# YOCO decoder: gated linear attention, then stick-breaking attention with shared keys

A Trainium2 kernel in Tile, and a series of changes to it. Each change is traced through the code, then its result is given.

The kernel runs a gated linear attention layer over four groups of 512 tokens, then a stick-breaking attention layer over eight head pairs and the same four groups, and writes a normalised output. The projections and the attention products of layer 1 are made on the PE from high and low F32R parts, with weight blocks going through `wraw` and `wsp`, activations through `act`, `m4` and `m2`, and sums in the PSUM pools `pl`, `pz` and `pw`. Python generators interleave the work: in layer 0 `play` visits the side generators at each yield of the main one, each with its own delay and interval, and in layer 1 `go` paces the projections against the attention steps. The PE keeps program order through `manual_schedule`, while Tile schedules the other engines (apart from ACT, DVE and SP inside `start`), places the semaphores and hands out slots at first writes. Most token results that later phases read pass through DRAM tiles such as `xn_d`, `x1_d` and `og_d`.

## The inputs

The reference program's inputs, by name, type and shape:

~~~text
x: float32 [1, 2048, 1024]
c: float32 [1, 1024]
norm_gain: float32 [2, 1024]
w_ada: float32 [2, 1024, 3072]
b_ada: float32 [2, 3072]
gla_w_in: float32 [1, 1024, 3088]
gla_w_gk2: float32 [1, 16, 512]
gla_b_gk: float32 [1, 512]
gla_o_gain: float32 [1, 256]
gla_w_out: float32 [1, 1024, 1024]
kv_gain: float32 [1024]
kv_w_ada: float32 [1024, 2048]
kv_b_ada: float32 [2048]
w_kv: float32 [1024, 2048]
sb_w_in: float32 [1, 1024, 2048]
sb_w_out: float32 [1, 1024, 1024]
final_gain: float32 [1024]
~~~

## The kernel

This version passes the check below.

~~~python
from contextlib import ExitStack, nullcontext
import numpy as np
import concourse.bass as bass
import concourse.tile as tile
from concourse import mybir
from concourse._compat import with_exitstack
F32 = mybir.dt.float32
F32R = mybir.dt.float32r
AF = mybir.ActivationFunctionType
ALU = mybir.AluOpType
PSUM = bass.MemoryType.PSUM
DRAM = bass.MemoryType.DRAM
P = 128
D = 1024
KT = D // P
SEQ = 2048
TG = 512
NG = SEQ // TG
GH = 4
GV = 256
SBP = 8
EPS = 1e-6
GAINS = (("norm_gain", 16), ("kv_gain", 8), ("final_gain", 8), ("o_gain", 2))
VECS = GAINS + (("c", 8), ("b_ada", 48), ("kv_b_ada", 16), ("b_gk", 4))
GN = 16.0
QS = 128.0 ** -0.5
SCALE_B = 64.0 ** -0.5
@with_exitstack
def yoco_kernel(ctx: ExitStack, tc: tile.TileContext, I: dict, O: dict):
    nc = tc.nc
    cpool = ctx.enter_context(tc.tile_pool(name="cpool", bufs=1))
    act = ctx.enter_context(tc.tile_pool(name="act", bufs=12))
    wraw = ctx.enter_context(tc.tile_pool(name="wraw", bufs=3))
    wsp = ctx.enter_context(tc.tile_pool(name="wsp", bufs=10))
    m4 = ctx.enter_context(tc.tile_pool(name="m4", bufs=14))
    m2 = ctx.enter_context(tc.tile_pool(name="m2", bufs=22))
    pl = ctx.enter_context(tc.tile_pool(name="pl", bufs=4, space=PSUM))
    pz = ctx.enter_context(tc.tile_pool(name="pz", bufs=2, space=PSUM))
    pw = ctx.enter_context(tc.tile_pool(name="pw", bufs=2, space=PSUM))
    po = pl
    dram = ctx.enter_context(tc.tile_pool(name="dram", bufs=1, space=DRAM))
    def t2(name, dt=F32):
        return m2.tile([P, TG], dt, tag="m2", name=name)
    def t4(name, shape, dt=F32):
        return m4.tile(shape, dt, tag="m4", name=name)
    def tact(name):
        return act.tile([P, 2, TG], F32R, tag="act", name=name)
    def bank(pool, name):
        return pool.tile([P, 512], F32, tag=pool.name, name=name)
    PE, ACT, DVE = mybir.EngineType.PE, mybir.EngineType.Activation, mybir.EngineType.DVE
    ctx.enter_context(tc.manual_schedule(engines={PE}))
    ident = cpool.tile([P, P], F32, tag="ident", name="ident")
    nc.gpsimd.memset(ident, 1.0)
    nc.gpsimd.affine_select(ident, ident, pattern=[[-1, P]], compare_op=ALU.is_equal,
                            fill=0.0, base=0, channel_multiplier=1)
    mean_d = cpool.tile([P, P], F32, tag="mean_d", name="mean_d")
    nc.vector.memset(mean_d, 1.0 / D)
    mean_v = cpool.tile([P, P], F32, tag="mean_v", name="mean_v")
    nc.vector.memset(mean_v, 1.0 / GV)
    ones = cpool.tile([P, 1], F32, tag="ones", name="ones")
    nc.vector.memset(ones, 1.0)
    epsc = cpool.tile([P, 1], F32, tag="epsc", name="epsc")
    nc.vector.memset(epsc, EPS)
    vecs = cpool.tile([P, sum(n for _, n in VECS)], F32, tag="vecs", name="vecs")
    nc.sync.dma_start(vecs, I["vecs"])
    off, V = 0, {}
    for name, n in VECS:
        V[name] = vecs[:, off:off + n]
        off += n
    gains = vecs[:, 0:sum(n for _, n in GAINS)]
    nc.vector.tensor_scalar(gains, gains, -0.5, None, op0=ALU.mult)
    c_col, b_ada, norm_gain = V["c"], V["b_ada"], V["norm_gain"]
    kv_b_ada, kv_gain, final_gain = V["kv_b_ada"], V["kv_gain"], V["final_gain"]
    b_gk, o_gain = V["b_gk"], V["o_gain"]
    s_col = cpool.tile([P, KT], F32, tag="s_col", name="s_col")
    nc.scalar.activation(s_col, c_col, AF.Sigmoid)
    nc.vector.tensor_tensor(s_col, s_col, c_col, op=ALU.mult)
    mods = {}
    def load_half(name, src, hf):
        raw = wraw.tile([P, 4, 256], F32, tag="wraw", name=f"wr_{name}_{hf}")
        nc.sync.dma_start(raw, src[:, 4 * hf:4 * hf + 4, :])
        hi = wsp.tile([P, 4, 256], F32R, tag="wsp", name=f"wh_{name}_{hf}")
        lo = wsp.tile([P, 4, 256], F32R, tag="wsp", name=f"wl_{name}_{hf}")
        return raw, hi, lo
    def load_split(name, src):
        out = []
        for hf in range(2):
            raw, hi, lo = load_half(name, src, hf)
            nc.scalar.activation(hi, raw, AF.Copy)
            nc.vector.tensor_tensor(lo, raw, hi.bitcast(F32), op=ALU.subtract)
            out += [(hi[:, j], lo[:, j]) for j in range(4)]
        return out
    def load_scaled(name, src, out, a):
        for hf in range(2):
            raw, hi, lo = load_half(name, src, hf)
            out += [(hi[:, j], lo[:, j]) for j in range(4)]
            for j in range(4):
                kt = 4 * hf + j
                s = a[:, kt:kt + 1]
                with relaxed(100):
                    nc.scalar.activation(hi[:, j], raw[:, j], AF.Copy, scale=s)
                    nc.vector.scalar_tensor_tensor(lo[:, j], raw[:, j], s, hi[:, j].bitcast(F32),
                                                 op0=ALU.mult, op1=ALU.subtract)
                yield
    def mm3(out, w, blk, x, order=range(KT), first=True, last=True):
        end = len(order) - 1
        for i, kt in enumerate(order):
            hi, lo = w[kt]
            hi = hi[:, blk * P:(blk + 1) * P]
            lo = lo[:, blk * P:(blk + 1) * P]
            nc.tensor.matmul(out, hi, x[kt][0], start=first and i == 0, stop=False)
            nc.tensor.matmul(out, hi, x[kt][1], start=False, stop=False)
            nc.tensor.matmul(out, lo, x[kt][0], start=False, stop=last and i == end)
            yield
    def urgent():
        return tc.high_priority(offset=1000)
    def relaxed(n):
        return tc.high_priority(offset=-n) if n else nullcontext()
    def result(gen):
        while True:
            try:
                next(gen)
            except StopIteration as e:
                return e.value
    def run(gen):
        for _ in gen:
            pass
    def chain(*gens):
        for x in gens:
            yield from x
    def pause(n):
        for _ in range(n):
            yield
    def weave(main, *sides):
        for i, _ in enumerate(main):
            for gen, start, every in sides:
                if i >= start and (i - start) % every == 0:
                    next(gen, None)
    class Sumsq:
        def __init__(self, name, n=TG, later=0):
            self.name, self.n, self.acc = name, n, t2(f"ss_{name}")[:, 0:n]
            self.count, self.later = 0, later
        def add(self, x):
            i, self.count = self.count, self.count + 1
            with relaxed(self.later):
                if i == 0:
                    nc.scalar.activation(self.acc, x, AF.Square)
                else:
                    s = t2(f"sq_{self.name}_{i}")[:, 0:self.n]
                    nc.scalar.activation(s, x, AF.Square)
                    nc.vector.tensor_tensor(self.acc, self.acc, s, op=ALU.add)
    def sumsq_steps(name, xs, later=0):
        ss = Sumsq(name, later=later)
        for x in xs:
            ss.add(x)
            yield
        return ss.acc
    def rstd(name, sq, mean, n=TG):
        ms = bank(po, f"ms_{name}")[:, 0:n]
        sq = sq if isinstance(sq, list) else [sq]
        for i, x in enumerate(sq):
            nc.tensor.matmul(ms, mean, x, start=i == 0, stop=i == len(sq) - 1)
        r = t2(f"r_{name}")[:, 0:n]
        q = t2(f"rq_{name}")[:, 0:n]
        nc.scalar.activation(r, ms, AF.Ln, bias=epsc)
        nc.scalar.activation(r, r, AF.Exp, scale=-0.5)
        nc.scalar.activation(q, r, AF.Square)
        nc.vector.scalar_tensor_tensor(q, ms, epsc, q, op0=ALU.add, op1=ALU.mult)
        nc.vector.scalar_tensor_tensor(r, q, -3.0, r, op0=ALU.add, op1=ALU.mult)
        return r
    def split(hi, lo, src):
        nc.scalar.activation(hi, src, AF.Copy)
        nc.vector.tensor_tensor(lo, src, hi.bitcast(F32), op=ALU.subtract)
        return hi, lo
    def ada_rows(name, w, j, pool):
        acc = t4(f"aa_{name}_{j}", [P, D])
        for kt in range(KT):
            raw = pool.tile([P, D], F32, tag=pool.name, name=f"wa_{name}_{j}_{kt}")
            nc.sync.dma_start(raw, w[kt * P:(kt + 1) * P, j * D:(j + 1) * D])
            s = s_col[:, kt:kt + 1]
            if kt == 0:
                nc.vector.tensor_scalar(acc, raw, s, None, op0=ALU.mult)
            else:
                nc.vector.scalar_tensor_tensor(acc, raw, s, acc, op0=ALU.mult, op1=ALU.add)
            yield
        return acc
    def ada_sum(pc, acc):
        for f in range(8):
            nc.tensor.matmul(pc[:, f:f + 1], acc[:, f * P:(f + 1) * P], ones, start=True, stop=True)
    def new_cond(name, n):
        mods[name] = cpool.tile([P, 8 * n], F32, tag=f"cond_{name}", name=f"cond_{name}")
        return mods[name]
    def ada(name, w, b, j0, n):
        cond = new_cond(name, n)
        for j in range(n):
            acc = yield from ada_rows(name, w, j0 + j, wraw)
            for _ in range(3):
                yield
            pc = bank(po, f"pc_{name}_{j}")
            ada_sum(pc, acc)
            nc.vector.tensor_tensor(cond[:, 8 * j:8 * j + 8], pc[:, 0:8],
                                    b[:, 8 * (j0 + j):8 * (j0 + j) + 8], op=ALU.add)
            yield
    def modulation(name, gain, cond):
        a = cpool.tile([P, KT], F32, tag=f"a_{name}", name=f"a_{name}")
        nc.vector.scalar_tensor_tensor(a, cond[:, 8:16], 1.0, gain, op0=ALU.add, op1=ALU.mult)
        return a, cond[:, 0:8]
    x1_d = [dram.tile([P, KT, TG], F32, tag=f"x1_{g}", name=f"x1_{g}") for g in range(NG)]
    xn_d = [dram.tile([P, KT, 2, TG], F32, tag=f"xn_{g}", name=f"xn_{g}") for g in range(NG)]
    og_d = [dram.tile([P, SBP, TG], F32, tag=f"og_{g}", name=f"og_{g}") for g in range(NG)]
    def load_x(g, i, name="x"):
        t = t4(f"{name}_{g}_{i}", [P, 2, TG])
        nc.sync.dma_start(t, I["x"][g][:, 2 * i:2 * i + 2, :])
        return [t[:, 0], t[:, 1]]
    def normed_in(T):
        r = rstd(f"x{T.g}", T.ss, mean_d)
        yield
        yield
        for i in range(4):
            xs = load_x(T.g, i, "xx")
            for j in range(2):
                modulate(T, 2 * i + j, xs[j], r)
                yield
    def new_h(g, kt):
        name = f"h_{g}_{kt}"
        return tact(name) if kt < 4 else t4(name, [P, 2, TG], F32R)
    def modulate(T, kt, src, r):
        a, b = mods["l0m"]
        h = new_h(T.g, kt)
        xn = t2(f"xn_{T.g}_{kt}")
        nc.vector.tensor_tensor(xn, src, r, op=ALU.mult)
        nc.scalar.activation(xn, xn, AF.Identity, bias=b[:, kt:kt + 1], scale=a[:, kt:kt + 1])
        T.hs.append(split(h[:, 0], h[:, 1], xn))
    def start():
        T = start_group(0)
        w = I["w_ada"][0]
        rows = [ada_rows("l0", w, j, act) for j in range(2)]
        xs, sq = [], []
        for i in range(4):
            xs += load_x(0, i)
            for kt in (2 * i, 2 * i + 1):
                sq.append(t2(f"sq_x0_{kt}"))
                nc.scalar.activation(sq[kt], xs[kt], AF.Square)
        for _ in range(6):
            next(rows[0])
        r = rstd("x0", sq, mean_d)
        cond, pcs = new_cond("l0", 2), []
        for j in range(2):
            acc = result(rows[j])
            if j:
                gate_weights()
                ahead.append(next(blocks))
            pcs.append(bank(po, f"pc_l0_{j}"))
            ada_sum(pcs[j], acc)
        for j in range(2):
            cols = slice(8 * j, 8 * j + 8)
            nc.vector.tensor_tensor(cond[:, cols], pcs[j][:, 0:8], b_ada[:, cols], op=ALU.add)
        a, b = mods["l0m"] = modulation("l0", norm_gain[:, 0:8], cond)
        def scaled(kt):
            h = new_h(0, kt)
            xn = t2(f"xn_0_{kt}")
            nc.vector.scalar_tensor_tensor(xn, xs[kt], a[:, kt:kt + 1], r, op0=ALU.mult, op1=ALU.mult)
            nc.scalar.activation(h[:, 0], xn, AF.Identity, bias=b[:, kt:kt + 1])
            return h, xn
        ready = [scaled(0)]
        for kt in range(KT):
            if kt + 1 < KT:
                ready.append(scaled(kt + 1))
            h, xn = ready[kt]
            nc.vector.scalar_tensor_tensor(h[:, 1], xn, b[:, kt:kt + 1], h[:, 0].bitcast(F32),
                                           op0=ALU.add, op1=ALU.subtract)
            T.hs.append((h[:, 0], h[:, 1]))
        return T
    masks = cpool.tile([P, 2, TG], mybir.dt.bfloat16, tag="masks", name="masks")
    nc.gpsimd.memset(masks, 1.0)
    nc.gpsimd.memset(masks[:, 0].rearrange("p (c t) -> p c t", t=64)[:, :, 0:1], 0.0)
    nc.gpsimd.memset(masks[:, 1].rearrange("p (c t) -> p c t", t=128)[:, :, 0:1], 0.0)
    states = [t4(f"state{i}", [P, GH, GV]) for i in range(2)]
    nc.gpsimd.memset(states[0], 0.0)
    lrw = cpool.tile([P, KT, 32], F32R, tag="lrw", name="lrw")
    gk2 = cpool.tile([96, 512], F32R, tag="gk2", name="gk2")
    def gate_weights():
        raw = m2.tile([P, KT, 16], F32, tag="m2", name="lrw_raw")
        nc.sync.dma_start(raw, I["w_lr"])
        raw2 = m2.tile([96, 512], F32, tag="m2", name="gk2_raw")
        nc.sync.dma_start(raw2, I["w_gk2"])
        with urgent():
            nc.scalar.activation(lrw[:, :, 0:16], raw, AF.Copy)
            nc.vector.tensor_tensor(lrw[:, :, 16:32], raw, lrw[:, :, 0:16].bitcast(F32), op=ALU.subtract)
            nc.scalar.activation(gk2, raw2, AF.Copy)
            nc.vector.tensor_tensor(gk2[64:96], raw2[64:96], gk2[64:96].bitcast(F32), op=ALU.subtract)
    def gate_low_rank(T):
        pr = bank(po, f"plr_{T.g}")
        for kt in range(KT):
            nc.tensor.matmul(pr[0:32], lrw[:, kt], T.hs[kt][0], start=kt == 0, stop=False)
            nc.tensor.matmul(pr[0:32], lrw[:, kt], T.hs[kt][1], start=False, stop=kt == KT - 1)
            yield
        T.lr = t2(f"lr_{T.g}", F32R)
        with urgent():
            hi, lo, again = T.lr[0:32], T.lr[32:64], T.lr[64:96]
            nc.scalar.activation(hi, pr[0:32], AF.Copy)
            nc.scalar.activation(again, pr[0:32], AF.Copy)
            nc.vector.tensor_tensor(lo, pr[0:32], hi.bitcast(F32), op=ALU.subtract)
    def gate(T, h):
        n = f"{T.g}_{h}"
        u = bank(po, f"u_{n}")
        nc.tensor.matmul(u, gk2[:, h * P:(h + 1) * P], T.lr[0:96], start=True, stop=True)
        bg = b_gk[:, h:h + 1]
        gk = t2(f"gk_{n}")
        e = t2(f"e_{n}")
        nc.vector.tensor_scalar(gk, u, bg, 0.0, op0=ALU.add, op1=ALU.min)
        nc.scalar.activation(e, u, AF.Abs, bias=bg)
        nc.scalar.activation(e, e, AF.Exp, scale=-1.0)
        nc.scalar.activation(e, e, AF.Ln, bias=1.0)
        nc.vector.tensor_tensor(gk, gk, e, op=ALU.subtract)
        b64 = e
        b128 = t2(f"b128_{n}")
        b64c = b64.rearrange("p (c t) -> p c t", t=64)
        b128c = b128.rearrange("p (c t) -> p c t", t=128)
        nc.vector.tensor_tensor_scan(b64, masks[:, 0], gk, 0.0, ALU.mult, ALU.add)
        nc.vector.tensor_tensor_scan(b128, masks[:, 1], gk, 0.0, ALU.mult, ALU.add)
        bl = m2.tile([P, 8], F32, tag="bl", name=f"bl_{n}", bufs=2)
        nc.vector.tensor_scalar(bl[:, 0:4], b128c[:, :, 127], 1.0 / GN, None, op0=ALU.mult)
        nc.vector.tensor_scalar(bl[:, 4:8], b64c[:, 0::2, 63], 1.0 / GN, None, op0=ALU.mult)
        G = Piece()
        G.ke, G.kf, G.kn, G.qe, G.qf = gk, t2(f"kf_{n}"), t2(f"kn_{n}"), b64, b128
        nc.scalar.activation(G.ke, b64, AF.Exp, scale=-1.0 / GN)
        for s in range(4):
            nc.scalar.activation(G.kf[:, s * P:(s + 1) * P], b128[:, s * P:(s + 1) * P], AF.Exp,
                                 bias=bl[:, s:s + 1], scale=-1.0 / GN)
            nc.scalar.activation(G.kn[:, s * 64:(s + 1) * 64], b64c[:, 2 * s, :], AF.Exp,
                                 bias=bl[:, 4 + s:5 + s], scale=-1.0 / GN)
        nc.scalar.activation(G.qe, b64, AF.Exp, scale=1.0 / GN)
        nc.scalar.activation(G.qf, b128, AF.Exp, scale=1.0 / GN)
        G.dec = m2.tile([P, 4], F32, tag="dec", name=f"dec_{n}", bufs=3)
        nc.scalar.activation(G.dec, bl[:, 0:4], AF.Exp)
        T.G[h] = G
    def qkv(T, h):
        n = f"{T.g}_{h}"
        wv = next_weight()
        v = t4(f"v_{n}", [P, 4, GV])
        for half in range(2):
            pv = bank(pl, f"pv_{n}_{half}")
            steps = [(kt, s) for s in range(2) for kt in range(KT)]
            if T.g == h == half == 0:
                steps.sort()
            for i, (kt, s) in enumerate(steps):
                o = pv[:, s * GV:(s + 1) * GV]
                hi, lo = wv[kt]
                t0 = (2 * half + s) * P
                xh, xl = T.hs[kt][0][:, t0:t0 + P], T.hs[kt][1][:, t0:t0 + P]
                nc.tensor.matmul(o, xh, hi, start=i == 0, stop=False)
                nc.tensor.matmul(o, xh, lo, start=False, stop=False)
                nc.tensor.matmul(o, xl, hi, start=False, stop=i == len(steps) - 1)
                if i % 2:
                    yield
            with urgent():
                nc.scalar.activation(v[:, 2 * half:2 * half + 2], pv, AF.Copy)
        wkq = next_weight()
        G = T.G[h]
        G.v = v
        pk = bank(pl, f"pk_{n}")
        yield from mm3(pk, wkq, 0, T.hs)
        with urgent():
            nc.vector.tensor_tensor(G.ke, pk, G.ke, op=ALU.mult)
            kn = G.kn[:, 0:256].rearrange("p (c t) -> p c t", t=64)
            nc.vector.tensor_tensor(kn, pk.rearrange("p (c t) -> p c t", t=64)[:, 0::2, :], kn, op=ALU.mult)
            nc.vector.tensor_tensor(G.kf, pk, G.kf, op=ALU.mult)
        pq = bank(pl, f"pq_{n}")
        yield from mm3(pq, wkq, 1, T.hs)
        with urgent():
            nc.vector.scalar_tensor_tensor(G.qe, pq, QS, G.qe, op0=ALU.mult, op1=ALU.mult)
            nc.vector.scalar_tensor_tensor(G.qf, pq, QS, G.qf, op0=ALU.mult, op1=ALU.mult)
    def gla(T, h):
        n = f"{T.g}_{h}"
        G = T.G.pop(h)
        psc = bank(pw, f"psc_{n}")
        for s in range(4):
            c0 = s * P
            nc.tensor.matmul(psc[:, c0:c0 + P], G.ke[:, c0:c0 + P], G.qe[:, c0:c0 + P], start=True, stop=True)
            nc.tensor.matmul(psc[0:64, c0 + 64:c0 + P], G.kn[:, s * 64:(s + 1) * 64],
                             G.qe[:, c0 + 64:c0 + P], start=True, stop=True)
            yield
        sc = t2(f"sc_{n}")
        with urgent():
            nc.scalar.activation(sc, psc, AF.Copy)
        sc3 = sc.rearrange("p (c t) -> p c t", t=P)
        nc.gpsimd.affine_select(sc3, sc3, pattern=[[0, 4], [1, P]], compare_op=ALU.is_ge,
                                fill=0.0, base=0, channel_multiplier=-1)
        pkt = bank(pw, f"pkt_{n}")
        for s in range(4):
            nc.tensor.transpose(pkt[:, s * P:(s + 1) * P], G.kf[:, s * P:(s + 1) * P], ident)
        kft = t2(f"kft_{n}")
        with urgent():
            nc.vector.tensor_copy(kft, pkt)
        for _ in range(6):
            yield
        pos = [bank(pz, f"po_{n}_{v2}") for v2 in range(2)]
        old, new = states[T.g % 2][:, h], states[(T.g + 1) % 2][:, h]
        part = t4(f"st_{n}", [P, 3, GV])
        st = [old] + [part[:, i] for i in range(3)] + [new]
        for s in range(4):
            cols = slice(s * P, (s + 1) * P)
            for v2 in range(2):
                nc.tensor.matmul(pos[v2][:, cols], G.v[:, s, v2 * P:(v2 + 1) * P], sc[:, cols],
                                 start=s == 0, stop=False)
            if s % 2 == 0:
                pst = bank(pw, f"pst_{n}_{s}")
            inc = [pst[:, i * GV:(i + 1) * GV] for i in range(2)]
            nc.tensor.matmul(inc[s % 2], kft[:, cols], G.v[:, s], start=True, stop=True)
            if s % 2:
                with urgent():
                    for i in range(2):
                        j = s - 1 + i
                        nc.vector.scalar_tensor_tensor(st[j + 1], st[j], G.dec[:, j:j + 1], inc[i],
                                                       op0=ALU.mult, op1=ALU.add)
            yield
        for _ in range(8):
            yield
        for s in range(4):
            cols = slice(s * P, (s + 1) * P)
            for v2 in range(2):
                nc.tensor.matmul(pos[v2][:, cols], st[s][:, v2 * P:(v2 + 1) * P], G.qf[:, cols],
                                 start=False, stop=s == 3)
            yield
        with urgent():
            ss = result(sumsq_steps(f"o{n}", pos))
        for _ in range(5):
            yield
        r = rstd(f"o{n}", ss, mean_v)
        on = t4(f"on_{n}", [P, 2, TG])
        for v2 in range(2):
            nc.vector.scalar_tensor_tensor(on[:, v2], pos[v2], o_gain[:, v2:v2 + 1], r,
                                           op0=ALU.mult, op1=ALU.mult)
        T.on[h] = on
        yield
    def out_gate(T, h):
        n = f"{T.g}_{h}"
        wg = next_weight()
        for v2 in range(2):
            pg = bank(pl, f"pg_{n}_{v2}")
            yield from mm3(pg, wg, v2, T.hs)
            sg = t2(f"sg_{n}_{v2}")
            nc.scalar.activation(sg, pg, AF.Sigmoid)
            nc.vector.tensor_tensor(sg, pg, sg, op=ALU.mult)
            T.sg[h, v2] = sg
    def gated(T, h):
        on = T.on.pop(h)
        for v2 in range(2):
            sg = T.sg.pop((h, v2))
            nc.vector.tensor_tensor(sg, on[:, v2], sg, op=ALU.mult)
            og = tact(f"og_{T.g}_{h}_{v2}")
            T.og.append(split(og[:, 0], og[:, 1], sg))
    def out_proj(T):
        g = T.g
        gt = mods["g0"]
        T.x1 = []
        for fp in range(4):
            w = next_weight()
            x1 = t4(f"x1_{g}_{fp}", [P, 2, TG])
            nc.sync.dma_start(x1, I["x"][g][:, 2 * fp:2 * fp + 2, :])
            py = [bank(pl, f"py_{g}_{2 * fp + j}") for j in range(2)]
            for hf in range(2) if fp == 0 else ():
                for j in range(2):
                    yield from mm3(py[j], w, j, T.og, range(4 * hf, 4 * hf + 4), hf == 0, hf == 1)
            for j in range(2):
                f = 2 * fp + j
                if fp:
                    yield from mm3(py[j], w, j, T.og)
                with relaxed(100):
                    nc.vector.scalar_tensor_tensor(x1[:, j], py[j], gt[:, f:f + 1], x1[:, j],
                                                 op0=ALU.mult, op1=ALU.add)
                T.x1.append(x1[:, j])
            nc.sync.dma_start(x1_d[g][:, 2 * fp:2 * fp + 2, :], x1)
    def normed_out(T):
        g = T.g
        ss = yield from sumsq_steps(f"y{g}", T.x1, 100)
        for _ in range(10):
            yield
        r = rstd(f"y{g}", ss, mean_d)
        for f in range(KT):
            nc.vector.tensor_tensor(T.x1[f], T.x1[f], r, op=ALU.mult)
            xn = tact(f"x1n_{g}_{f}")
            split(xn[:, 0], xn[:, 1], T.x1[f])
            nc.sync.dma_start(xn_d[g][:, f], xn.bitcast(F32))
            yield
    class Piece:
        pass
    def start_group(g):
        T = Piece()
        T.g, T.hs, T.G, T.on, T.sg, T.og = g, [], {}, {}, {}, []
        return T
    def squares_in(T):
        T.ss = yield from sumsq_steps(f"x{T.g}", (x for i in range(4) for x in load_x(T.g, i)))
    def call(f, *a):
        f(*a)
        yield
    def weight_blocks():
        for g in range(NG):
            seq = [("v", 0), ("kq", 0), ("v", 1), ("kq", 1), ("v", 2), ("kq", 2), ("g", 0),
                   ("v", 3), ("kq", 3), ("g", 1), ("g", 2), ("g", 3)] + [("out0", i) for i in range(4)]
            for kind, i in seq:
                yield load_split(f"{kind}{g}_{i}", I["w_" + kind][i])
    blocks = weight_blocks()
    ahead = []
    def next_weight():
        if not ahead:
            ahead.append(next(blocks))
        w = ahead.pop()
        n = next(blocks, None)
        if n is not None:
            ahead.append(n)
        return w
    sides = []
    def spawn(gen, delay=0, every=1):
        sides.append([gen, delay, every])
        return gen
    def play(main):
        for _ in main:
            for f in list(sides):
                if f[1] > 0:
                    f[1] -= 1
                else:
                    f[1] = f[2] - 1
                    try:
                        next(f[0])
                    except StopIteration:
                        sides.remove(f)
    def heads(T):
        for h in range(GH):
            while T.ready <= h:
                yield
            yield from gla(T, h)
    def gates(T):
        for h in range(GH):
            while h not in T.on or (h, 1) not in T.sg:
                yield
            gated(T, h)
            yield
    def is_ready(T):
        T.ready += 1
        yield
    biases = cpool.tile([P, 4 * SBP], F32, tag="biases", name="biases")
    def bias_sums(i):
        which, m = (("w_kv", "kvm"), ("w_qg", "l1m"))[i]
        b = mods[m][1]
        def total(p, acc):
            pb = bank(po, f"pb_{i}_{p}")[:, 0:2 * P]
            for j in range(2):
                nc.tensor.transpose(pb[:, j * P:(j + 1) * P], acc[:, j * P:(j + 1) * P], ident)
            at = 4 * p + 2 * i
            nc.vector.tensor_reduce(biases[:, at:at + 2], pb.rearrange("p (j t) -> p j t", j=2),
                                    axis=mybir.AxisListType.X, op=ALU.add)
        def load(p, hf):
            raw = wsp.tile([P, 4, 256], F32R, tag="wsp", name=f"wb_{i}_{p}_{hf}").bitcast(F32)
            nc.sync.dma_start(raw, I[which][p][:, 4 * hf:4 * hf + 4, :])
            return raw
        seq = [(p, hf) for p in range(SBP) for hf in range(2)]
        raw, before = load(*seq[0]), None
        for n, (p, hf) in enumerate(seq):
            yield
            if hf == 0:
                acc = t2(f"bs_{i}_{p}")[:, 0:2 * P]
            with relaxed(200):
                for j in range(4):
                    kt = 4 * hf + j
                    s = b[:, kt:kt + 1]
                    if kt == 0:
                        nc.vector.tensor_scalar(acc, raw[:, j], s, None, op0=ALU.mult)
                    else:
                        nc.vector.scalar_tensor_tensor(acc, raw[:, j], s, acc, op0=ALU.mult, op1=ALU.add)
            if hf and before:
                total(*before)
            if hf:
                before = p, acc
            if n + 1 < len(seq):
                raw = load(*seq[n + 1])
        yield
        total(*before)
    def layer0():
        with tc.manual_schedule(engines={PE, ACT, DVE, mybir.EngineType.SP}):
            T = start()
        after = iter(())
        slow = ada("g0", I["w_ada"][0], b_ada, 2, 1)
        for g in range(NG):
            T.ready = 0
            first = qkv(T, 0)
            for _ in gate_low_rank(T):
                if g == 0:
                    next(first)
            spawn(slow, 1, 9)
            spawn(call(gate, T, 0), 3)
            spawn(after, 10, 2)
            extra = spawn(bias_sums(g - 2), 40, 9) if g > 1 else iter(())
            mix, gat = spawn(heads(T)), spawn(gates(T))
            N = start_group(g + 1) if g + 1 < NG else None
            for h, g_h in ((0, ()), (1, ()), (2, (0,)), (3, (1, 2, 3))):
                if h + 1 < GH:
                    spawn(call(gate, T, h + 1), 14)
                yield from first if h == 0 else qkv(T, h)
                spawn(is_ready(T), 6)
                for i in g_h:
                    if i == 2 and N:
                        spawn(squares_in(N), 8, 1)
                    yield from out_gate(T, i)
            run(mix)
            run(gat)
            into = normed_in(N) if N else prepare_pair(0)
            spawn(into, 2, 4 if N else 3)
            yield from out_proj(T)
            run(into)
            run(slow)
            run(extra)
            after = normed_out(T)
            if g == 0:
                slow = ada("kv", I["kv_w_ada"], kv_b_ada, 0, 2)
            if g == 1:
                mods["kvm"] = modulation("kv", kv_gain, mods["kv"])
                slow = ada("l1", I["w_ada"][1], b_ada[:, 24:48], 0, 3)
            if g == 2:
                mods["l1m"] = modulation("l1", norm_gain[:, 8:16], mods["l1"])
                mods["g1"] = mods["l1"][:, 16:24]
            T = N
        last.append(after)
    A, B = slice(0, 64), slice(64, 128)
    def new_weights(p):
        W = Piece()
        W.w = {}
        return W
    def pair_weights(p, W, i):
        which, m = (("w_kv", "kvm"), ("w_qg", "l1m"))[i]
        W.w[which] = []
        return load_scaled(f"{which}{p}", I[which][p], W.w[which], mods[m][0])
    def pair_bias(p, i):
        at = 4 * p + 2 * i
        return biases[:, at:at + 1], biases[:, at + 1:at + 2]
    LIN_STEPS = 4 * KT + 1
    def pair_linear(p, g, W, Ls):
        L = Piece()
        prev = Ls[g - 1] if g else None
        Ls.append(L)
        xs = []
        for kt in range(KT):
            x = tact(f"xb_{p}_{g}_{kt}")
            nc.sync.dma_start(x.bitcast(F32), xn_d[g][:, kt])
            xs.append((x[:, 0], x[:, 1]))
        n = f"{p}_{g}"
        pv = bank(pl, f"lv_{n}")
        yield from mm3(pv, W.w["w_kv"], 1, xs)
        bk, bv = pair_bias(p, 0)
        vt = t2(f"vt_{n}")
        nc.scalar.activation(vt, pv, AF.Identity, bias=bv)
        L.last = m2.tile([P, 1], F32, tag="vlast", name=f"vl_{n}", bufs=2)
        nc.gpsimd.tensor_copy(L.last, vt[:, TG - 1:TG])
        dv = t2(f"dv_{n}")
        nc.vector.tensor_tensor(dv[:, 1:], vt[:, 0:TG - 1], vt[:, 1:], op=ALU.subtract)
        if prev is None:
            nc.gpsimd.tensor_scalar(dv[:, 0:1], vt[:, 0:1], -1.0, None, op0=ALU.mult)
        else:
            nc.gpsimd.tensor_tensor(dv[:, 0:1], prev.last, vt[:, 0:1], op=ALU.subtract)
        pk = bank(pl, f"lk_{n}")
        yield from mm3(pk, W.w["w_kv"], 0, xs)
        L.k = t4(f"k_{n}", [P, 2, TG], F32R)
        nc.scalar.activation(L.k[A, 0], pk[A], AF.Identity, bias=bk[A])
        nc.scalar.activation(L.k[B, 1], pk[B], AF.Identity, bias=bk[B])
        nc.vector.scalar_tensor_tensor(L.k[B, 0], pk[A], bk[A], L.k[A, 0].bitcast(F32),
                                       op0=ALU.add, op1=ALU.subtract)
        nc.vector.scalar_tensor_tensor(L.k[A, 1], pk[B], bk[B], L.k[B, 1].bitcast(F32),
                                       op0=ALU.add, op1=ALU.subtract)
        pq = bank(pl, f"lq_{n}")
        yield from mm3(pq, W.w["w_qg"], 0, xs)
        bq, bgt = pair_bias(p, 1)
        L.q = t4(f"q_{n}", [P, 2, TG], F32R)
        L.ql = [t2(f"ql{h}_{n}", F32R) for h in range(2)]
        nc.scalar.activation(L.q[A, 0], pq[A], AF.Identity, bias=bq[A])
        nc.scalar.activation(L.q[B, 1], pq[B], AF.Identity, bias=bq[B])
        nc.vector.scalar_tensor_tensor(L.ql[0][A], pq[A], bq[A], L.q[A, 0].bitcast(F32),
                                       op0=ALU.add, op1=ALU.subtract)
        nc.vector.scalar_tensor_tensor(L.ql[1][B], pq[B], bq[B], L.q[B, 1].bitcast(F32),
                                       op0=ALU.add, op1=ALU.subtract)
        for x in (L.q[:, 0], L.q[:, 1]), L.ql:
            nc.sync.dma_start(x[0][B].bitcast(F32), x[0][A].bitcast(F32))
            nc.sync.dma_start(x[1][A].bitcast(F32), x[1][B].bitcast(F32))
        pg = bank(pl, f"lg_{n}")
        for i, _ in enumerate(mm3(pg, W.w["w_qg"], 1, xs)):
            yield
            if i == 5:
                pd = bank(pl, f"pd_{n}")
                for s in range(4):
                    nc.tensor.transpose(pd[:, s * P:(s + 1) * P], dv[:, s * P:(s + 1) * P], ident)
                L.v = t4(f"v2_{n}", [P, 4, 2, 2, 64], F32R)
                pd4 = pd.rearrange("p (s h d) -> p s h d", s=4, h=2)
                nc.scalar.activation(L.v[:, :, :, 0], pd4, AF.Copy)
                nc.vector.tensor_tensor(L.v[:, :, :, 1], pd4, L.v[:, :, :, 0].bitcast(F32), op=ALU.subtract)
        L.g = t2(f"g_{n}")
        nc.scalar.activation(L.g, pg, AF.Sigmoid, bias=bgt)
        nc.vector.scalar_tensor_tensor(L.g, pg, bgt, L.g, op0=ALU.add, op1=ALU.mult)
    class Unit:
        def __init__(self, p, g, h, c, Ls, before):
            self.p, self.g, self.h, self.c = p, g, h, c
            self.Ls, self.before = Ls, before
            self.diag = c == g
            self.n = f"{p}_{g}_{h}_{c}"
            self.S, self.split = [], []
        def scores(self, tb):
            L, h, diag = self.Ls[self.g], self.h, self.diag
            k = self.Ls[self.c].k
            w = (tb + 1) * P if diag else TG
            tcol = slice(tb * P, (tb + 1) * P)
            z = bank(pz, f"z_{self.n}_{tb}")[:, 0:w]
            nc.tensor.matmul(z, L.q[:, h, tcol], k[:, h, 0:w], start=True, stop=False)
            nc.tensor.matmul(z, L.ql[h][:, tcol], k[:, h, 0:w], start=False, stop=True)
            s_ = t2(f"S_{self.n}_{tb}")
            s = s_[:, 0:w]
            nc.scalar.activation(s, z, AF.Sigmoid, scale=-SCALE_B)
            if diag:
                nc.gpsimd.affine_select(s[:, w - P:], s[:, w - P:], pattern=[[-1, P]],
                                        compare_op=ALU.is_gt, fill=1.0, base=0, channel_multiplier=1)
            nc.vector.tensor_tensor_scan(s[:, ::-1], s[:, ::-1], s[:, ::-1],
                                       1.0 if diag else self.before.S[tb][:, 0:1], ALU.mult, ALU.min)
            self.S.append(s_)
        def turn(self, sb):
            t0 = sb if self.diag else 0
            pt = bank(pw, f"pt_{self.n}_{sb}")
            for tb in range(t0, 4):
                nc.tensor.transpose(pt[:, tb * P:(tb + 1) * P], self.S[tb][:, sb * P:(sb + 1) * P], ident)
            hi = t2(f"sh_{self.n}_{sb}", F32R)[:, t0 * P:]
            lo = t2(f"sl_{self.n}_{sb}", F32R)[:, t0 * P:]
            nc.scalar.activation(hi, pt[:, t0 * P:], AF.Copy, bias=-1.0)
            nc.vector.scalar_tensor_tensor(lo, pt[:, t0 * P:], -1.0, hi.bitcast(F32),
                                           op0=ALU.add, op1=ALU.subtract)
            self.split.append((hi, lo))
        def values(self, sb):
            if self.diag and sb == 0:
                self.o = bank(po, f"o_{self.n}")
            elif sb == 0:
                self.o = self.before.o
            t0 = sb if self.diag else 0
            o = self.o[:, t0 * P:]
            v = self.Ls[self.c].v[:, sb, self.h].rearrange("p a d -> p (a d)")
            hi, lo = self.split[sb]
            nc.tensor.matmul(o, v, hi, start=self.diag and sb == 0, stop=False)
            nc.tensor.matmul(o, v, lo, start=False, stop=self.c == 0 and sb == 3)
            if self.c == 0 and sb == 3:
                self.finish()
        def finish(self):
            p, g, h = self.p, self.g, self.h
            L = self.Ls[g]
            mine = slice(64 * h, 64 * h + 64)
            other = slice(64 - 64 * h, 128 - 64 * h)
            if h == 0:
                L.o = t2(f"oB_{p}_{g}")
            tmp = t2(f"ot_{p}_{g}_{h}")
            nc.scalar.activation(tmp[mine], self.o[other], AF.Copy)
            nc.vector.tensor_tensor(L.o[mine], self.o[mine], tmp[mine], op=ALU.add)
            if h == 1:
                nc.vector.tensor_tensor(L.o, L.o, L.g, op=ALU.mult)
                if p < SBP - 1:
                    nc.sync.dma_start(og_d[g][:, p], L.o)
                else:
                    last_ogs[g][p] = split(t2(f"ogh_{g}", F32R), t2(f"ogl_{g}", F32R), L.o)
    FINAL_STEPS = 8 * KT
    last_ogs = {g: {} for g in range(NG)}
    def final_inputs(g):
        for i in range(SBP - 1):
            name = f"ogs_{g}_{i}"
            og = tact(name) if g % 2 == 0 or i < 5 else t4(name, [P, 2, TG], F32R)
            raw = og[:, 1].bitcast(F32)
            nc.sync.dma_start(raw, og_d[g][:, i, :])
            with relaxed(50):
                last_ogs[g][i] = split(og[:, 0], og[:, 1], raw)
            yield
    def final(g, t0=0, n=TG):
        gt = mods["g1"]
        cols = slice(t0, t0 + n)
        ogs = [tuple(x[:, cols] for x in last_ogs[g][i]) for i in range(SBP)]
        name = f"{g}_{t0}"
        x2s = []
        ss = Sumsq(f"f{name}", n)
        ahead = [load_split(f"f{name}_0", I["w_out1"][0])]
        for fp in range(4):
            w = ahead.pop()
            if fp < 3:
                ahead.append(load_split(f"f{name}_{fp + 1}", I["w_out1"][fp + 1]))
            x2 = t4(f"x2_{name}_{fp}", [P, 2, TG])[:, :, 0:n]
            nc.sync.dma_start(x2, x1_d[g][:, 2 * fp:2 * fp + 2, cols])
            pys = [bank(pl, f"pf_{name}_{2 * fp + j}")[:, 0:n] for j in range(2)]
            for hf in range(2):
                for j in range(2):
                    yield from mm3(pys[j], w, j, ogs, range(4 * hf, 4 * hf + 4), hf == 0, hf == 1)
            for j in range(2):
                f = 2 * fp + j
                with relaxed(100):
                    nc.vector.scalar_tensor_tensor(x2[:, j], pys[j], gt[:, f:f + 1], x2[:, j],
                                                   op0=ALU.mult, op1=ALU.add)
                x2s.append(x2[:, j])
                ss.add(x2[:, j])
        r = rstd(f"f{name}", ss.acc, mean_d, n)
        for f in range(KT):
            with relaxed(400):
                nc.vector.scalar_tensor_tensor(x2s[f], x2s[f], final_gain[:, f:f + 1], r,
                                               op0=ALU.mult, op1=ALU.mult)
            nc.sync.dma_start(O["y"][g][:, f, cols], x2s[f])
    LAG_T, LAG_V = 5, 2
    AHEAD = (0.1, 0.0, 0.15, 0.6)
    Ws = {}
    def prepare_pair(p):
        Ws[p] = new_weights(p)
        for i in range(2):
            yield from pair_weights(p, Ws[p], i)
    def layer1(after):
        Ls = {p: [] for p in range(SBP)}
        weave(pair_linear(0, 0, Ws[0], Ls[0]), (after, 0, 2))
        turns, values = [], []
        def final_all():
            seq = [final(g) for g in range(NG - 1)]
            seq += [final(NG - 1, i * TG // 2, TG // 2) for i in range(2)]
            for i, gen in enumerate(seq):
                ahead = final_inputs(i + 1) if i + 1 < NG else iter(())
                if i == 0:
                    yield from final_inputs(0)
                for j in range(FINAL_STEPS):
                    next(gen)
                    if i and j == (8 if i < 4 else 14):
                        run(seq[i - 1])
                    if j >= 32 and j % 4 == 0:
                        next(ahead, None)
                    yield
                run(ahead)
            run(seq[-1])
        finals = final_all()
        def step(gens, at):
            for f in gens:
                gen, n, f0, f1 = f[:4]
                want = min(n, int(n * (at - f0) / (f1 - f0) + 1e-6))
                while f[4] < want:
                    next(gen, None)
                    f[4] += 1
        def projections():
            for p in range(SBP):
                for g in range(NG):
                    side, start, every = iter(()), 0, 2
                    if g == 0:
                        if p == 0:
                            continue
                        side = pair_weights(p, Ws[p], 1)
                    elif g == NG - 1 and p + 1 < SBP:
                        Ws[p + 1] = new_weights(p + 1)
                        side, start = pair_weights(p + 1, Ws[p + 1], 0), LIN_STEPS // 2
                    for i, _ in enumerate(pair_linear(p, g, Ws[p], Ls[p])):
                        if i >= start and (i - start) % every == 0:
                            next(side, None)
                        yield
                    run(side)
                    yield
        stream = projections()
        made = [0]
        def project(n):
            while made[0] < n and next(stream, 0) is None:
                made[0] += 1
        for p in range(SBP):
            for g in range(NG):
                units = []
                for h in range(2):
                    before = None
                    for c in range(g, -1, -1):
                        before = Unit(p, g, h, c, Ls[p], before)
                        units.append(before)
                fill = [[after, 26, 0, 1, 0]] if p == 0 and g < 2 else []
                if p == SBP - 1 and g + 1 == NG:
                    fill.append([finals, FINAL_STEPS + SBP - 1, 0, 1.0, 0])
                n0, n1 = made[0], int(LIN_STEPS * (NG * p + g + 1 + AHEAD[g]))
                steps = [(u, j) for u in units for j in range(4)]
                def go(at):
                    step(fill, at)
                    project(n0 + int(at * (n1 - n0) + 1e-6))
                for i, (u, j) in enumerate(steps):
                    u.scores(j)
                    turns.append((u, j))
                    go((i + 0.7) / len(steps))
                    if len(values) > LAG_V:
                        v = values.pop(0)
                        v[0].values(v[1])
                    go((i + 1) / len(steps))
                    if len(turns) > LAG_T:
                        t = turns.pop(0)
                        t[0].turn(t[1])
                        values.append(t)
                project(LIN_STEPS * (NG * p + g + 1))
                for f in fill:
                    if f[0] is not finals and (f[0] is not after or g):
                        run(f[0])
        while turns or values:
            for _ in range(3):
                next(finals)
            if turns:
                t = turns.pop(0)
                t[0].turn(t[1])
                values.append(t)
            for _ in range(3):
                next(finals)
            if len(values) > (LAG_V if turns else 0):
                v = values.pop(0)
                v[0].values(v[1])
        run(finals)
    last = []
    play(layer0())
    layer1(last[0])
def _col(a):
    a = np.asarray(a).reshape(-1)
    return np.ascontiguousarray(a.reshape(-1, P).T)
def _blocks(w, n):
    w = np.asarray(w)
    return np.ascontiguousarray(w.reshape(KT, P, w.shape[1] // n, n).transpose(2, 1, 0, 3))
def _pair(a, b, n=P):
    return np.ascontiguousarray(np.concatenate([_blocks(a, n), _blocks(b, n)], axis=3))
def layout(inp):
    inp = {k: np.asarray(v) for k, v in inp.items()}
    wi = inp["gla_w_in"][0]
    kd = 512
    return {
        "x": np.ascontiguousarray(inp["x"][0].reshape(NG, TG, KT, P).transpose(0, 3, 2, 1)),
        "vecs": np.concatenate([_col(inp[{"b_gk": "gla_b_gk", "o_gain": "gla_o_gain"}.get(name, name)])
                                for name, _ in VECS], axis=1),
        "w_ada": inp["w_ada"],
        "kv_w_ada": inp["kv_w_ada"],
        "w_kq": _pair(wi[:, kd:2 * kd], wi[:, 0:kd]),
        "w_v": _blocks(wi[:, 2 * kd:2 * kd + D], 256),
        "w_g": _blocks(wi[:, 2 * kd + D:2 * kd + 2 * D], 256),
        "w_lr": _blocks(wi[:, 2 * kd + 2 * D:], 16)[0],
        "w_gk2": np.tile(inp["gla_w_gk2"][0], (6, 1)),
        "w_out0": _blocks(inp["gla_w_out"][0], 256),
        "w_kv": _pair(inp["w_kv"][:, :D], inp["w_kv"][:, D:]),
        "w_qg": _pair(inp["sb_w_in"][0][:, :D], inp["sb_w_in"][0][:, D:]),
        "w_out1": _blocks(inp["sb_w_out"][0], 256),
    }
def kernel(**inputs):
    import concourse.bacc as _bacc
    from concourse.bass_utils import run_bass_kernel_spmd as _run
    nc = _bacc.Bacc("TRN2", target_bir_lowering=False, num_devices=1)
    arrays, I = {}, {}
    for name, a in layout(inputs).items():
        arrays[f"in_{name}_dram"] = a = np.ascontiguousarray(a)
        I[name] = nc.dram_tensor(f"in_{name}_dram", a.shape, mybir.dt.from_np(a.dtype), kind="ExternalInput").ap()
    O = {"y": nc.dram_tensor("out_y_dram", (NG, P, KT, TG), F32, kind="ExternalOutput").ap()}
    with tile.TileContext(nc) as tc:
        yoco_kernel(tc, I, O)
    r = _run(nc, [arrays], core_ids=[0])
    y = r.results[0]["out_y_dram"]
    return np.ascontiguousarray(y.transpose(0, 3, 2, 1).reshape(1, SEQ, D))
~~~

## The check

Each version is built for the chip and then run in the instruction-level simulator with its race detector on. The run must end, and the outputs must be finite and agree with the reference within bounds. A version can fail by a data race (a PSUM bank conflict among them), a semaphore race, a deadlock, NaN or inf, wrong values, a read of memory that it has not written, or a refusal by the build. The simulator fills memory that was never written with NaN and refuses most reads of bytes that still belong to an earlier tile. Tile gives a tile its slot at its first write; tiles of one tag take their slots in the order in which the code first writes them, while other ready work may be reordered; a deadlock over slots is found when the kernel is built.

## Change 1, to the kernel above

~~~diff
--- before.py
+++ after.py
@@ -569,10 +569,9 @@
                         nc.vector.tensor_scalar(acc, raw[:, j], s, None, op0=ALU.mult)
                     else:
                         nc.vector.scalar_tensor_tensor(acc, raw[:, j], s, acc, op0=ALU.mult, op1=ALU.add)
-            if hf and before:
+            if hf == 0 and before:
                 total(*before)
-            if hf:
-                before = p, acc
+            before = p, acc
             if n + 1 < len(seq):
                 raw = load(*seq[n + 1])
         yield
@@ -881,12 +880,11 @@
                     if len(values) > LAG_V:
                         v = values.pop(0)
                         v[0].values(v[1])
-                    go((i + 1) / len(steps))
+                    step(fill, (i + 1) / len(steps))
                     if len(turns) > LAG_T:
                         t = turns.pop(0)
                         t[0].turn(t[1])
                         values.append(t)
-                project(LIN_STEPS * (NG * p + g + 1))
                 for f in fill:
                     if f[0] is not finals and (f[0] is not after or g):
                         run(f[0])
~~~

The change makes `bias_sums` call `total` for the previous pair when `hf == 0`, and in `layer1` replaces the second `go` of each step with `step(fill, ...)` and removes the closing `project` call. Two things are to be checked: whether `before` holds the finished `acc` of its own pair at each `total`, and whether every field of `Ls[p][g]` is set before `scores`, `values` or `finish` uses it.

In `bias_sums` the tuple `before` is set to `(p, acc)` on every half, and `acc` becomes a new tile only at `hf == 0`. At (p, 0) the tuple still holds the tile of p - 1, whose eighth `kt` was added at (p - 1, 1). So `total` gets finished sums for pairs 0 to 6, and the `total` after the loop takes pair 7. Each load is emitted beside two weight blocks and the previous half, at most 10 of the 10 `wsp` slots, so it waits for no later PE work.

`stream` gives 33 steps per `pair_linear`, from (0, 1) on. In each, `L.k` is set at step 17, `L.q` and `L.ql` at 25, `L.v` at 31 and `L.g` at 33. `go((i + 0.7) / len(steps))` alone ends the groups of pair 0 at 34, 65, 102 and 150 steps, where the next groups need 33, 66, 99 and 132. Pair 1 ends at 167, 197, 234 and 282 for 165, 198, 231 and 264, and each later pair adds 132 to both, until `stream` ends at 1023 in group 2 of pair 7.

Only the second group of a pair ends short, by one step: 65 for 66, 197 for 198 and so on. `L.k`, `L.q`, `L.ql` and `L.v` exist by then, and the first `go` of the third group emits int(38 * 0.7 / 24) = 1 step, which sets `L.g` well before `finish`.

Verdict: it passes the check.

Result: the version passed the check.

## Change 2, on top of change 1

This one passes the check and is taken as given; a later change starts from it.

~~~diff
--- before.py
+++ after.py
@@ -609,7 +609,6 @@
             yield from out_proj(T)
             run(into)
             run(slow)
-            run(extra)
             after = normed_out(T)
             if g == 0:
                 slow = ada("kv", I["kv_w_ada"], kv_b_ada, 0, 2)
@@ -624,7 +623,8 @@
     A, B = slice(0, 64), slice(64, 128)
     def new_weights(p):
         W = Piece()
-        W.w = {}
+        W.acc = t2(f"wacc_{p}").rearrange("p (i f) -> p i f", i=2)
+        W.w, W.bias = {}, [None, None]
         return W
     def pair_weights(p, W, i):
         which, m = (("w_kv", "kvm"), ("w_qg", "l1m"))[i]
@@ -880,11 +880,12 @@
                     if len(values) > LAG_V:
                         v = values.pop(0)
                         v[0].values(v[1])
-                    step(fill, (i + 1) / len(steps))
+                    go((i + 1) / len(steps))
                     if len(turns) > LAG_T:
                         t = turns.pop(0)
                         t[0].turn(t[1])
                         values.append(t)
+                project(LIN_STEPS * (NG * p + g + 1))
                 for f in fill:
                     if f[0] is not finals and (f[0] is not after or g):
                         run(f[0])
~~~

## Change 3, on top of change 1

~~~diff
--- before.py
+++ after.py
@@ -590,7 +590,7 @@
             spawn(slow, 1, 9)
             spawn(call(gate, T, 0), 3)
             spawn(after, 10, 2)
-            extra = spawn(bias_sums(g - 2), 40, 9) if g > 1 else iter(())
+            extra = spawn(bias_sums(g - 2), 60, 11) if g > 1 else iter(())
             mix, gat = spawn(heads(T)), spawn(gates(T))
             N = start_group(g + 1) if g + 1 < NG else None
             for h, g_h in ((0, ()), (1, ()), (2, (0,)), (3, (1, 2, 3))):
@@ -880,11 +880,12 @@
                     if len(values) > LAG_V:
                         v = values.pop(0)
                         v[0].values(v[1])
-                    step(fill, (i + 1) / len(steps))
+                    go((i + 1) / len(steps))
                     if len(turns) > LAG_T:
                         t = turns.pop(0)
                         t[0].turn(t[1])
                         values.append(t)
+                project(LIN_STEPS * (NG * p + g + 1))
                 for f in fill:
                     if f[0] is not finals and (f[0] is not after or g):
                         run(f[0])
~~~

The change starts `bias_sums` after 60 ticks instead of 40 and steps it every 11 instead of 9, and restores the second `go` and the closing `project` call in `layer1`. Two things are to be checked: whether each `wsp` load of `bias_sums` can get a slot before the PE reaches the `total` that needs it, and whether `biases` is complete before `pair_bias` is used.

Call k of `bias_sums`, from 0, comes at tick 61 + 11 * k. Call 15 emits the load of (7, 1) at tick 226, and call 17 the last `total` at 248. In group 3 `qkv` and `out_gate` take 192 ticks, so `out_proj` has 193 to 256, its `fp` = 3 starts at 241 and the j = 1 matmuls of that block at 249. `prepare_pair(0)` steps every 3 ticks from 195. The `wsp` order is four `w_kv` tiles (195, 207), two of `w_qg` (219), the four of the `fp` = 3 block (before 225), then the (7, 1) load.

Those ten tiles fill `bufs=10`. `pair_linear` in layer 1 frees the first six. The other four are read for both j, so the j = 1 matmuls free them. The PE keeps program order, and before those matmuls stands `total`, which reads the `acc` that needs the (7, 1) load. The load waits for a slot, the PE for the load, the slot for the PE.

`biases` is complete in code order ahead of `layer1`, but the `xb_` loads there wait for `act` tiles in `T.og`, which `out_proj` cannot release.

Verdict: it deadlocks.

Result: the version deadlocked.

~~~text
DeadlockException: Deadlock detected!
Tile xb_0_0_4_8110 (needed by I-8111, InstDMACopy from kernel.py::644) is waiting for a slot of tag 'act' of pool 'act' (bufs=12); all of that tag's slots are held by og_3_0_0_7188, og_3_0_1_7192, og_3_1_0_7550, og_3_1_1_7554, og_3_2_0_7661, og_3_2_1_7665, og_3_3_0_7749, og_3_3_1_7753, xb_0_0_0_8102, xb_0_0_1_8104, xb_0_0_2_8106, xb_0_0_3_8108.
Tile wb_1_7_1_7978 (needed by I-7979, InstDMACopy from kernel.py::556) is waiting for a slot of tag 'wsp' of pool 'wsp' (bufs=10); all of that tag's slots are held by wh_out03_3_0_7947, wh_out03_3_1_7953, wh_w_kv0_0_7789, wh_w_kv0_1_7848, wh_w_qg0_0_7922, wl_out03_3_0_7948, wl_out03_3_1_7954, wl_w_kv0_0_7790, wl_w_kv0_1_7849, wl_w_qg0_0_7923.
[cut]
~~~

## Change 4, on top of change 2

~~~diff
--- before.py
+++ after.py
@@ -590,7 +590,7 @@
             spawn(slow, 1, 9)
             spawn(call(gate, T, 0), 3)
             spawn(after, 10, 2)
-            extra = spawn(bias_sums(g - 2), 40, 9) if g > 1 else iter(())
+            extra = spawn(bias_sums(g - 2), 10, 12) if g > 1 else iter(())
             mix, gat = spawn(heads(T)), spawn(gates(T))
             N = start_group(g + 1) if g + 1 < NG else None
             for h, g_h in ((0, ()), (1, ()), (2, (0,)), (3, (1, 2, 3))):
~~~

The change starts `bias_sums` after 10 ticks instead of 40 and steps it every 12 ticks instead of 9. Two things are to be checked: whether its last step falls within the ticks of `play`, so that `biases` is complete without a `run(extra)`, and whether its `wsp` tiles fit beside the blocks of `out_proj` and `prepare_pair` without a circular wait for slots.

The 18 calls of `bias_sums` now come at ticks 11 + 12 * k, the last `total` at 11 + 17 * 12 = 215. A group has 192 ticks of `qkv` and `out_gate` and 64 of `out_proj`, so the generator ends 41 ticks before the group does, in groups 2 and 3 alike, and `biases` is full before `layer1`.

Call 15 emits the load of (7, 1) at tick 191. At that point `wsp` has the block of the last `out_gate` (4), the first `out0` block (4) and the previous half (1), so the load makes 10 of 10. `prepare_pair(0)` starts at 195, behind it in slot order. The PE meets the last `total` during `fp` = 1 (209 to 224), needing only that load.

After that, `w_kv` (4) and two `out0` blocks make 12, and the second half of the later block waits for the matmuls of `fp` = 1, which do not read it. With `w_kv`, half of `w_qg` and the last block the count is 10; the other half waits for `fp` = 3, and the PE first reads it in `pair_linear`. Every release lies earlier on the PE than the read that waits for it.

Verdict: it passes the check.

Result: the version passed the check.
